# A change to a kernel

A Trainium2 kernel in raw Bass for eight cores. Each change is traced through the code before it is run; then its result is given, and at the end why.

## The inputs

From the reference program:

~~~python
D_MODEL = 1024
BATCH = 8
SEQ = 2048
DEPTH = 4
DEC_BATCH = 128
DEC_SEQ = 4
PAST_LEN = 16384
PAGE_SIZE = 128
EPS = 1e-6
N_A = (DEPTH + 1) // 2
N_B = DEPTH // 2
CHUNK = 128
D_V = 2 * D_MODEL
H_A = 8
HD_A = D_V // H_A
POOL_WINDOWS = (2, 4, 8, 16)
N_POOL_GROUPS = len(POOL_WINDOWS)
GD_B = D_MODEL // N_POOL_GROUPS
POOL_BUF = max(POOL_WINDOWS) - 1
D_FF = 2816
CONV_W = 3
kernel_name = "hybrid_gmlp_pool_convffn_step"
def setup_inputs(seed: int = 0) -> dict:
    key = jax.random.key(seed)
    ks = jax.random.split(key, 20)
    f32 = jnp.float32
    nrm = lambda k, shape, s: jax.random.normal(k, shape, f32) * s
    return {
        "x_prompt": nrm(ks[0], (BATCH, SEQ, D_MODEL), 1.0),
        "x_sample": nrm(ks[1], (DEC_BATCH, DEC_SEQ, D_MODEL), 1.0),
        "state_pool": nrm(ks[2], (N_B, DEC_BATCH, POOL_BUF, D_MODEL), 1.0),
        "state_ffn_conv": nrm(ks[3], (DEPTH, DEC_BATCH, CONV_W - 1, D_FF), 0.5),
        "norm_mix": 1.0 + nrm(ks[4], (DEPTH, D_MODEL), 0.05),
        "norm_ffn": 1.0 + nrm(ks[5], (DEPTH, D_MODEL), 0.05),
        "norm_final": 1.0 + nrm(ks[6], (D_MODEL,), 0.05),
        "w_in_a": nrm(ks[7], (N_A, D_MODEL, 2 * D_V), D_MODEL ** -0.5),
        "g_v_a": 1.0 + nrm(ks[8], (N_A, D_V), 0.05),
        "w_s_a": nrm(ks[9], (N_A, H_A, CHUNK, CHUNK), CHUNK ** -0.5),
        "b_s_a": 1.0 + nrm(ks[10], (N_A, H_A, CHUNK), 0.05),
        "w_out_a": nrm(ks[11], (N_A, D_V, D_MODEL), D_V ** -0.5),
        "w_pool_b": nrm(ks[12], (N_B, N_POOL_GROUPS, GD_B, GD_B), GD_B ** -0.5),
        "scale_b": 1.0 + nrm(ks[13], (N_B, D_MODEL), 0.1),
        "w_gate": nrm(ks[14], (DEPTH, D_MODEL, D_FF), D_MODEL ** -0.5),
        "w_val": nrm(ks[15], (DEPTH, D_MODEL, D_FF), D_MODEL ** -0.5),
        "conv_w": nrm(ks[16], (DEPTH, CONV_W, D_FF), CONV_W ** -0.5),
        "conv_b": nrm(ks[17], (DEPTH, D_FF), 0.01),
        "w_down": nrm(ks[18], (DEPTH, D_FF, D_MODEL), D_FF ** -0.5),
    }
~~~

## The kernel

This version passes the check below. Parts that the changes do not touch are left out, as marked.

~~~python
import numpy as np
from contextlib import ExitStack
import concourse.bass as bass
import concourse.mybir as mybir
from concourse.bass_utils import run_bass_kernel_spmd
F32 = mybir.dt.float32
BF16 = mybir.dt.bfloat16
I32 = mybir.dt.int32
AF = mybir.ActivationFunctionType
ALU = mybir.AluOpType
N_CORES = 8
D = 1024
# ... lines 13 to 17 left out
NG = 2
NP = 1024
NS = 32
NT = NP + NS
TB = [0, 384, 768, 1056]
TW = [384, 384, 288]
KC = 8
# ... lines 25 to 33 left out
def span(c):
    return c * 128, (128 if c < 8 else NS)
def cols(tt):
    return slice(TB[tt], TB[tt + 1])
class Job:
    def __init__(self, name, f):
        self.name = name
        self.f = f
        self.banks = ()
        self.back = ()
    def __getitem__(self, k):
        return self.f[k]
class Plan:
    def __init__(self):
        self.jobs = []
        self.value = {}
        self.num = {}
        self.ready = {}
        self.clock = 0.0
        self.later = []
        self.nlater = 0
        self.tags = set()
# ... lines 56 to 62 stand in the diff
        self.live = []
        self.head = 0
        self.pos = 0
    def up(self, sig, key=None, by=1):
        self.value[sig] = self.value.get(sig, 0) + by
        self.num[sig, key] = self.value[sig]
        return sig, self.value[sig]
    def job(self, name, cost=0.0, **f):
        j = Job(name, f)
        self.jobs.append(j)
        self.clock += cost
        return j
    def at(self, t, fn):
        self.later.append((t, self.nlater, fn))
        self.nlater += 1
        self.later.sort(key=lambda x: (x[0], x[1]))
    def after(self, d, fn):
        self.at(self.clock + d, fn)
# ... lines 81 to 93 left out
    def oldest(self):
        return min((b for b in range(8) if b not in self.held), key=lambda b: self.age[b])
    def oldest_pair(self):
        free = [p for p in PAIRS if p[0] not in self.held and p[1] not in self.held]
# ... lines 98 to 108 stand in the diff
        self.units[key] = self.stream[-1]
    def pump(self):
        while self.pos < len(self.stream):
            u = self.stream[self.pos]
# ... lines 113 to 120 left out
            u["sem"] = f"d_ring{self.pos % NRS}"
# ... lines 122 to 126 left out
            u["landed"] = self.up(u["sem"], u["key"], 16)
            self.live.append(u)
            self.pos += 1
    def ensure(self, key):
        self.pump()
        assert "off" in self.units[key], key
        return self.units[key]
    def release(self, key, signal):
        u = self.units[key]
        u["freed_by"] = signal
# ... lines 137 to 139 left out
def make_plan():
    p = Plan()
    up, after, at = p.up, p.after, p.at
# ... lines 143 to 161 left out
    def load_x(g, c):
        buf, k = ("xq", c - 3) if g == 0 and 3 <= c < 6 else ("xs", c % 3)
        p.job("load_x", g=g, c=c, buf=buf, k=k)
        up(f"d_{buf}{k}", (g, c), 16)
    def h_stat(g, tt):
        p.job("h_stat", g=g, tt=tt)
        for c in range(3 * tt, 3 * tt + 3):
            up("hsq", (g, c))
        up("hst", (g, tt))
    def h_prod(g, tt):
        p.job("h_prod", g=g, tt=tt)
        for c in range(3 * tt, 3 * tt + 3):
            up("hprod", (g, c))
    def h_mm(g, c):
        j = p.job("h_mm", 0.5, g=g, c=c)
        up("hmm", (g, c))
        p.give(j, p.oldest_pair())
        s = up("hcopy", (g, c))
        p.ready[6 * g, c // 3] = s
        p.given_back(j.banks, s)
# ... lines 182 to 184 left out
    def x_turn(g, c, banks=None, stg=False):
        j = p.job("x_turn", 1.15, g=g, c=c, stg=stg)
        s = up("xt", (g, c))
        if stg:
# ... lines 189 to 194 stand in the diff
        p.give(j, p.oldest_pair())
        if g + 1 < NG:
            up("ysq", (g, c))
        p.given_back(j.banks, up("yout", (g, c)))
# ... lines 199 to 201 left out
            up(f"d_y{c % 3}", (g, c), 16)
    def tok_stats(sid, tt, toks, groups, own):
        j = p.job("tok_stats", 0.15 * len(toks), sid=sid, tt=tt, toks=toks, groups=groups, own=own)
        up("tok", (sid, tt))
# ... lines 206 to 215 stand in the diff
            up("ssq", (sid, tt))
            box.append(b)
        def s2():
            p.job("rstd", sid=sid, tt=tt, bank=box[0])
            p.held.remove(box[0])
            p.given_back(box, up("ln", (sid, tt)))
            up("rstd", (sid, tt))
        def s3(i):
            p.job("hn", sid=sid, to=to, tt=tt, gidx=gidx, k0=2 * i)
            up("hn", (to, 2 * i, tt))
# ... lines 226 to 231 stand in the diff
            after(d0 + 3.8 + 1.6 * i, lambda i=i: s3(i))
        after(d0 + 8.6, lambda: s3(3))
    def residual(sid, dc, tt, sq, pl=None):
        up("res", (sid, dc, tt))
        if sq and 2 <= dc < 7:
            up("fold", (sid, dc - 1, tt))
        if sq:
            up("sq", (sid, dc, tt))
        if sq == "pool":
            up("xg", (sid, dc, tt))
    def pool_tile(g, l, sid, tt, done):
# ... lines 243 to 246 left out
        def stats():
            toks = [(i, c * 128, span(c)[1]) for i, c in enumerate(chunks)]
            if tt == 2:
                toks.append((3, NP - 15, 47))
            tok_stats(sid, tt, toks, [(128, 0, 3)] if tt < 2 else [(128, 0, 2), (NS, 2, 3), (47, 3, 4)], False)
            if tt == 2:
                p.job("h47", sid=sid, l=l)
                up("h47", sid)
        def z(c, h):
            jb = p.job("z", 0.45, g=g, l=l, sid=sid, tt=tt, c=c, h=h)
            up("z", (sid, c, h))
            p.give(jb, [p.oldest()])
            p.given_back(jb.banks, up("zc", (sid, c, h)))
        def hist():
# ... lines 261 to 270 left out
        def rows():
# ... lines 272 to 296 left out
    def tile_done(g, l, sid, tt, nxt):
        done = lambda: p.tags.add(("h", sid + 1, tt))
# ... lines 299 to 309 left out
        elif nxt == "ffn":
            std_norm(sid, sid + 1, tt, 4 + l, 2.5, (5, 6, 7), done)
        else:
            pool_tile(g, l + 1, sid, tt, done)
# ... lines 314 to 318 left out
    def conv_turn():
        j = p.job("conv_turn", 0.7, n=ncv[0])
        up("cvt", ncv[0])
        p.give(j, [p.oldest()])
        p.given_back(j.banks, up("as0", ncv[0]))
        ncv[0] += 1
    def conv_out(g, l, sid):
# ... lines 326 to 328 left out
        p.give(j, [p.oldest()])
        p.given_back(j.banks, up("cout", sid))
        for ci in range(3):
            up(f"d_cout{ci}", sid, 16)
    def prompt_out(l, sid):
        j = p.job("prompt_out", 0.25, l=l, sid=sid, free=("d_cout0", p.value["d_cout0"]))
        up("pro", sid)
        p.give(j, [p.oldest()])
        p.given_back(j.banks, up("proc", sid))
        up("d_cout0", ("p", sid), 16)
# ... lines 339 to 345 stand in the diff
        for ci in range(3):
            up(f"d_cin{ci}", "pvf", 16)
            up(f"d_cvb{ci}", "pvf", 16)
    def pvf_turn():
        j = p.job("pvf_turn", 0.7)
        up("pvf_t")
        p.give(j, [p.oldest()])
        p.given_back(j.banks, up("pvf"))
    def one(name, sig, by=1):
        def f():
            p.job(name)
            up(sig, None, by)
        return f
# ... lines 359 to 365 left out
    def ws_turn(sid):
        for hb in range(2):
            j = p.job("ws_turn", 0.9, sid=sid, hb=hb)
            stg_free[1] = up("ws", (sid, hb))
            p.give(j, [p.oldest()])
            p.given_back(j.banks, up("wsf", (sid, hb)))
# ... lines 372 to 486 left out
    def ffn(g, l, sid, nxt):
# ... lines 488 to 537 left out
        if nxt == "final":
# ... lines 539 to 542 left out
            if g + 1 < NG:
                def gmix_load():
# ... lines 545 to 552 left out
                def hm(c):
                    h_mm(g + 1, c)
                    if c % 3 == 2:
                        p.tags.add(("h", sid + 1, c // 3))
                after(0.4, gmix_load)
                for c in range(3):
                    after(5.0, lambda c=c: load_x(g + 1, c))
                for t in range(3):
                    after(16.0 + 18.0 * t, lambda t=t: hs(t))
                for c in range(9):
                    after(25.0 + 18.0 * (c // 3) + 3.0 * (c % 3), lambda c=c: hm(c))
        sq = {"final": "fin" if g == NG - 1 else None, "std": "std", "pool": "pool"}[nxt]
# ... lines 565 to 567 left out
        for dc, tt in order:
            u = p.ensure(("D", g, l, dc))
            jb = p.job("d", TW[tt] / 109.0, u=u, l=l, sid=sid, dc=dc, tt=tt, sq=sq)
            s = up("d", (sid, dc, tt))
            p.give(jb, [p.oldest()])
            residual(sid, dc, tt, sq)
            p.given_back(jb.banks, ("res", p.num["res", (sid, dc, tt)]))
# ... lines 575 to 577 left out
                tile_done(g, l, sid, tt, nxt)
            p.tick()
            if dc < nh and tt == 2:
                p.release(("D", g, l, dc), s)
# ... lines 582 to 625 stand in the diff
        p.job("bias_rows")
        stg_free[0] = up("brow")
    at(44.0, bias_rows)
    at(34.0, pvf_load)
    at(110.0, one("carry", "d_carry", 32))
    at(80.0, one("band_load", "d_band", 16))
    at(52.0, pvf_turn)
    sid = 0
# ... lines 634 to 642 left out
def build_program():
# ... lines 644 to 679 left out
    num, ready = plan.num, plan.ready
    def at(sig, key=None):
        return sig, num[sig, key]
    es = ExitStack()
    with es:
# ... lines 685 to 696 left out
        xT, _, _ = alloc("xT", [128, KC, NT], F32)
        ring, _, _ = alloc("ring", [128, RING // 2], BF16)
        ident, _, _ = alloc("ident", [128, 128], F32)
        identB, _, _ = alloc("identB", [128, 128], BF16)
        maskT, _, _ = alloc("maskT", [128, 128], F32)
        onesb, _, _ = alloc("onesb", [128, 128], BF16)
        epsb, _, _ = alloc("epsb", [128, 1], F32)
# ... lines 704 to 712 left out
        rstd, o_rstd, _ = alloc("rstd", [128, NT], F32)
# ... lines 714 to 716 left out
        nwt, _, _ = alloc("nwt", [128, 2], F32)
# ... lines 718 to 722 left out
        hst, _, _ = alloc("hst", [128, 3, 4], F32)
        hB, _, e_hB = alloc("hB", [128, KC, NT], BF16, cursor[0])
# ... lines 725 to 735 left out
        h47, _, e_h47 = alloc("h47", [128, KC, 47], F32, e_sqb)
# ... lines 737 to 743 left out
        xbuf = {"xs": xs, "xq": xq}
# ... lines 745 to 755 left out
        def pair(b, n=1024):
            return psum[:, b * 512:b * 512 + n]
        sem = {s: es.enter_context(nc.semaphore("s_" + s)) for s in plan.value}
# ... lines 759 to 764 left out
            def wait_ge(self, sig, value):
                if self.seen.get(sig, 0) < value:
                    self.h.wait_ge(sem[sig], value)
                    self.seen[sig] = value
        def xs_slot(g, c):
            return ("xq", c - 3) if g == 0 and 3 <= c < 6 else ("xs", c % 3)
# ... lines 771 to 773 left out
        def tensor_program():
            pe = Engine(nc.tensor)
            mm, tr = nc.tensor.matmul, nc.tensor.transpose
            def bank_free(j):
                for s in j.back:
                    pe.wait_ge(*s)
            def h_mm(j):
                g, c = j["g"], j["c"]
                n = span(c)[1]
                pe.wait_ge(*at("identB"))
                pe.wait_ge(*at("hprod", (g, c)))
                bank_free(j)
                pv = pair(j.banks[0]).rearrange("p (k c) -> p k c", c=128)
                for kc in range(KC):
                    i = mm(pv[:, kc, 0:n], lhsT=ht[0:n, c % 3, kc * 128:(kc + 1) * 128], rhs=identB[0:n, 0:n], start=True, stop=True)
                i.then_inc(sem["hmm"], 1)
            def x_turn(j):
                g, c = j["g"], j["c"]
                n = span(c)[1]
                if j["stg"]:
                    src, k = stg, c % 2
                    pe.wait_ge(*at(f"d_x2{k}", (g, c)))
                else:
                    name, k = xs_slot(g, c)
                    src = xbuf[name]
                    pe.wait_ge(*at(f"d_{name}{k}", (g, c)))
                pe.wait_ge(*at("d_ident"))
                bank_free(j)
                pv = pair(j.banks[0]).rearrange("p (k c) -> p k c", c=128)
# ... lines 803 to 808 stand in the diff
                pe.wait_ge(*at("res", (j["sid"], 7, c // 3)))
                bank_free(j)
                pv = pair(j.banks[0])
                for kc in range(KC):
                    i = tr(pv[0:n, kc * 128:(kc + 1) * 128], xT[:, kc, col0:col0 + n], ident[:])
                i.then_inc(sem["yt"], 1)
            def tok_stats(j):
                sid, tt = j["sid"], j["tt"]
                pe.wait_ge(*at("ones", 0))
                pe.wait_ge(*at("fold", (sid, 5, tt)))
                pe.wait_ge(*at("sq", (sid, 7, tt)))
                bank_free(j)
                for i, t0, n in j["toks"]:
                    for kc in (5, 6, 7):
                        ins = mm(bank(j.banks[0], i, i + 1)[0:n, :], lhsT=sq_of(tt, kc, j["own"])[:, t0 - TB[tt]:t0 - TB[tt] + n],
                                 rhs=onesb[:, 0:1], start=(kc == 5), stop=(kc == KC - 1))
                ins.then_inc(sem["tok"], 1)
            def ssq(j):
                sid, tt, dcs = j["sid"], j["tt"], j["dcs"]
# ... lines 828 to 834 stand in the diff
                i.then_inc(sem["ssq"], 1)
            def pvd_turn(j):
                for n in range(4):
                    pe.wait_ge(*at(f"d_vec{n}"))
                pe.wait_ge(*at("d_ident"))
                bank_free(j)
                for kc in range(KC):
                    i = tr(bank(j.banks[0], kc * 16, kc * 16 + 11), stg[0:11, 1, kc * 128:(kc + 1) * 128], ident[0:11, 0:11])
                i.then_inc(sem["pvd_t"], 1)
            def pvf_turn(j):
# ... lines 845 to 847 left out
                bank_free(j)
                for ci, f0, nf in BLOCKS:
                    i = tr(bank(j.banks[0], f0 * 16, (f0 + nf) * 16), cin[0:nf * 16, ci, :], ident[0:nf * 16, 0:nf * 16])
                i.then_inc(sem["pvf_t"], 1)
            def conv_turn(j):
                for ci in range(3):
                    pe.wait_ge(*at(f"d_cin{ci}", j["n"]))
                bank_free(j)
                for ci, f0, nf in BLOCKS:
                    i = tr(bank(j.banks[0], f0 * 16, (f0 + nf) * 16), cin[0:nf * 16, ci, :], ident[0:nf * 16, 0:nf * 16])
                i.then_inc(sem["cvt"], 1)
            def conv_out(j):
                pe.wait_ge(*at("cst", j["sid"]))
                bank_free(j)
# ... lines 862 to 864 left out
            def prompt_out(j):
                pe.wait_ge("mT", num["mTt", (j["sid"], 2)])
# ... lines 867 to 869 left out
            def ws_turn(j):
                pe.wait_ge(*at("d_ws", j["sid"]))
                pe.wait_ge(*at("d_ident"))
# ... lines 873 to 887 left out
            def v(j):
                c, h = j["c"], j["h"]
                col0, n = span(c)
# ... lines 891 to 914 left out
            def s(j):
                sid, c, jj = j["sid"], j["c"], j["j"]
                k = c % 2
                pe.wait_ge(*at("ones", 0))
# ... lines 919 to 969 left out
            def d(j):
                dc, tt = j["dc"], j["tt"]
                w = wview(j["u"])
                pe.wait_ge("mT", num["mTt", (j["sid"], tt)])
# ... lines 974 to 982 left out
            def z(j):
                sid, tt, c, h = j["sid"], j["tt"], j["c"], j["h"]
                col0, n = span(c)
# ... lines 986 to 990 left out
                for q in range(2):
                    for cc in range(2):
                        kc = 4 * h + 2 * q + cc
                        i = mm(bank(j.banks[0], q * 256, (q + 1) * 256)[0:n, :], lhsT=hB[:, kc, col0:col0 + n], rhs=w[:, kc, :], start=(cc == 0), stop=(cc == 1))
                i.then_inc(sem["z"], 1)
            def hist(j):
# ... lines 997 to 1002 left out
                i.then_inc(sem["hist"], 1)
            def rows(j):
                pe.wait_ge(*at("h47", j["sid"]))
                bank_free(j)
                b = j.banks[0]
                for kc in range(KC):
                    i = tr(psum[0:47, b * 512 + kc * 128:b * 512 + (kc + 1) * 128], h47[:, kc, :], ident[:])
                i.then_inc(sem["rows"], 1)
            def po(j):
# ... lines 1012 to 1017 left out
                elif g > 0:
# ... lines 1019 to 1030 left out
                        mms.append((256, NS, wpv[:, 2 * gi + cc, (ec % 2) * 128:(ec % 2 + 1) * 128], pmB[:, 2 * gi + cc, :]))
                pe.wait_ge(*at("d_band"))
                pe.wait_ge(*at("zc", (sid, c0 + 2, ec // 4)))
                bank_free(j)
# ... lines 1035 to 1041 stand in the diff
                if j.name in work:
                    work[j.name](j)
        def scalar_program():
            a = Engine(nc.scalar)
            act = nc.scalar.activation
            squared = [("hsq", 0)]
            def junk_free():
                a.wait_ge(*squared[0])
            def ident_load(j):
                nc.scalar.dma_start(out=ident[:], in_=c_ident).then_inc(sem["d_ident"], 16)
# ... lines 1052 to 1059 stand in the diff
                    a.wait_ge(*at(f"d_{name}{k}", (g, c)))
                    junk_free()
                    act(out=junk[0:n, :], in_=xbuf[name][0:n, k, :], func=AF.Square, scale=1.0 / 32, accum_out=hst[0:n, 0, i:i + 1]).then_inc(sem["hsq"], 1)
                    squared[0] = at("hsq", (g, c))
            def h_mm(j):
                g, c = j["g"], j["c"]
                col0, n = span(c)
                a.wait_ge(*at("hmm", (g, c)))
                pv = pair(j.banks[0]).rearrange("p (k c) -> p k c", c=128)
                act(out=hB[:, :, col0:col0 + n], in_=pv[:, :, 0:n], func=AF.Copy).then_inc(sem["hcopy"], 1)
            def x_turn(j):
# ... lines 1071 to 1078 stand in the diff
                    n = span(c)[1]
                    a.wait_ge(*at("yt", (g, c)))
                    if c >= 4:
                        a.wait_ge(*at("yout", (g, c - 4)))
                    junk_free()
                    squared[0] = at("ysq", (g, c))
                    act(out=junk[0:n, :], in_=pair(j.banks[0])[0:n, :], func=AF.Square, scale=1.0 / 32, accum_out=vstat[0:n, c % 4, 0:1]).then_inc(sem["ysq"], 1)
            def rstd_(j):
# ... lines 1087 to 1089 left out
                a.wait_ge(*at("ones", 1))
                a.wait_ge(*at("ssq", (sid, tt)))
                act(out=rstd[:, cols(tt)], in_=bank(j["bank"], 0, TW[tt]), func=AF.Ln, bias=epsb[:, 0:1], scale=1.0 / D).then_inc(sem["ln"], 1)
                a.wait_ge(*at("ln", (sid, tt)))
                act(out=rstd[:, cols(tt)], in_=rstd[:, cols(tt)], func=AF.Exp, scale=-0.5).then_inc(sem["rstd"], 1)
            def square(sid, dc, tt, out):
                a.wait_ge(*at("res", (sid, dc, tt)))
                act(out=out, in_=xT[:, dc, cols(tt)], func=AF.Square).then_inc(sem["sq"], 1)
            def o(j):
                square(j["sid"], j["dc"], j["tt"], hB[:, j["dc"], cols(j["tt"])])
            def d(j):
                sid, dc, tt, sq = j["sid"], j["dc"], j["tt"], j["sq"]
                if sq in ("std", "fin"):
                    square(sid, dc, tt, hB[:, dc, cols(tt)])
                elif sq == "pool":
# ... lines 1105 to 1108 left out
                    act(out=hB[:, dc, cols(tt)], in_=xT[:, dc, cols(tt)], func=AF.Copy, scale=pvd[:, dc, j["l"] + 1:j["l"] + 2]).then_inc(sem["xg"], 1)
            def po(j):
                square(j["psid"], j["ec"], j["tt"], hB[:, j["ec"], cols(j["tt"])])
            def z(j):
                sid, tt, c, h = j["sid"], j["tt"], j["c"], j["h"]
                col0, n = span(c)
# ... lines 1115 to 1123 left out
            def hist(j):
                a.wait_ge(*at("hist", j["sid"]))
                act(out=pmB[:, :, :], in_=bank(j.banks[0], 0, KC * NS).rearrange("p (k c) -> p k c", c=NS), func=AF.Copy).then_inc(sem["pmB"], 1)
            def rows(j):
# ... lines 1128 to 1130 left out
                a.wait_ge(*at("rows", sid))
                act(out=stg[0:47, 1, :], in_=pair(j.banks[0])[0:47, :], func=AF.Copy, scale=nws[0:47, 2, 3:4]).then_inc(sem["rowc"], 1)
# ... lines 1133 to 1135 left out
            def conv_turn(j):
# ... lines 1137 to 1163 left out
            def v(j):
# ... lines 1165 to 1174 left out
                act(out=junk[0:n, :], in_=vsb[0:n, hs], func=AF.Square, scale=DV ** -0.5, accum_out=vstat[0:n, c % 2, h:h + 1]).then_inc(sem["vsq"], 1)
# ... lines 1176 to 1182 left out
            def v_samp(j):
# ... lines 1184 to 1190 left out
                act(out=junk[:, 0:512], in_=vsb[:, 0:512], func=AF.Square, scale=DV ** -0.5, accum_out=vstat[:, 0, 0:1]).then_inc(sem["vsq"], 1)
            def conv(j):
# ... lines 1193 to 1195 left out
                if ("fold", (sid - 1, 5, 2)) in num:
# ... lines 1197 to 1203 left out
                elif tt == 0:
                    act(out=bank(b, 0, 2), in_=ident[:, 0:2], func=AF.Copy, scale=0.0)
# ... lines 1206 to 1212 left out
                act(out=cb[:, cu, 0:nt], in_=cb[:, cu, 0:nt], func=AF.Silu).then_inc(sem["silu"], 1)
            def cst_(j):
                sid = j["sid"]
                a.wait_ge(*at("cb", (sid, 65)))
# ... lines 1217 to 1223 stand in the diff
                if j.name == "z":
                    last_z[0] = num["zc", (j["sid"], j["c"], j["h"])]
                if j.name in work:
                    work[j.name](j)
        def vector_program():
            v = Engine(nc.vector)
            tt_, ts_, stt, cp = nc.vector.tensor_tensor, nc.vector.tensor_scalar, nc.vector.scalar_tensor_tensor, nc.vector.tensor_copy
# ... lines 1231 to 1237 left out
            def rsqrt(n, k):
                x, y, t = vstat[0:n, k, 2:3], vstat[0:n, k, 3:4], nwt[0:n, 0:1]
                settle()
                step(ts_(out=y.bitcast(I32), in0=x.bitcast(I32), scalar1=-0.5, scalar2=float(0x5F3759DF), op0=ALU.mult, op1=ALU.add))
                for c in (-3.0, -12.0, -768.0):
# ... lines 1243 to 1245 left out
                    step(stt(out=y, in0=t, scalar=c, in1=y, op0=ALU.add, op1=ALU.mult))
                settle()
                return ts_(out=y, in0=y, scalar1=-1.0 / 8192, scalar2=None, op0=ALU.mult)
            def newton(bf, w):
                x, t, y = (bf[:, i, 0:w] for i in range(3))
                settle()
                step(ts_(out=y.bitcast(I32), in0=x.bitcast(I32), scalar1=-0.5, scalar2=float(0x5F3759DF), op0=ALU.mult, op1=ALU.add))
                for c in (-3.0, -12.0, -768.0):
# ... lines 1254 to 1258 left out
                    step(stt(out=y, in0=t, scalar=c, in1=y, op0=ALU.add, op1=ALU.mult))
                settle()
                return ts_(out=y, in0=y, scalar1=-1.0 / 8192, scalar2=None, op0=ALU.mult)
            def identB_(j):
                v.wait_ge(*at("d_ident"))
                cp(out=identB[:], in_=ident[:]).then_inc(sem["identB"], 1)
            def h_stat(j):
                g, tt = j["g"], j["tt"]
                v.wait_ge(*at("hsq", (g, 3 * tt + 2)))
                step(ts_(out=hst[:, 0, 0:3], in0=hst[:, 0, 0:3], scalar1=EPS, scalar2=None, op0=ALU.add))
                newton(hst, 3).then_inc(sem["hst"], 1)
            def h_prod(j):
                g, tt = j["g"], j["tt"]
                v.wait_ge(*at("hst", (g, tt)))
                v.wait_ge(*at("d_gmix", g))
                for i, c in enumerate(range(3 * tt, 3 * tt + 3)):
                    n = span(c)[1]
                    name, k = xs_slot(g, c)
# ... lines 1277 to 1282 stand in the diff
                pv = pair(j.banks[0])[0:n, :]
                if g + 1 < NG:
                    k = c % 4
                    v.wait_ge(*at("ysq", (g, c)))
                    step(ts_(out=vstat[0:n, k, 2:3], in0=vstat[0:n, k, 0:1], scalar1=EPS, scalar2=None, op0=ALU.add))
# ... lines 1288 to 1298 left out
                stt(out=out, in0=pv, scalar=rs, in1=gfin[0:n, :], op0=ALU.mult, op1=ALU.mult).then_inc(sem["yout"], 1)
            def tok_stats(j):
                sid, tt = j["sid"], j["tt"]
                v.wait_ge(*at("msm0"))
                if j["own"] is False and tt > 0:
                    v.wait_ge(*at("zc", (sid, 3 * tt - 1, 1)))
                v.wait_ge(*at("tok", (sid, tt)))
                for n, c0, c1 in j["groups"]:
                    i = ts_(out=nws[0:n, 0, c0:c1], in0=bank(j.banks[0], c0, c1)[0:n, :], scalar1=1.0 / D, scalar2=EPS, op0=ALU.mult, op1=ALU.add)
                i.then_inc(sem["tokin"], 1)
                v.wait_ge(*at("tokin", (sid, tt)))
                newton(nws, j["groups"][-1][2]).then_inc(sem["nws"], 1)
            def hn(j):
                tt, to = j["tt"], j["to"]
                v.wait_ge(*at("pvd"))
                v.wait_ge(*at("rstd", (j["sid"], tt)))
                for kc in (j["k0"], j["k0"] + 1):
                    stt(out=hB[:, kc, cols(tt)], in0=xT[:, kc, cols(tt)], scalar=pvd[:, kc, j["gidx"]:j["gidx"] + 1], in1=rstd[:, cols(tt)],
                        op0=ALU.mult, op1=ALU.mult).then_inc(sem["hn"], 1)
            def add(sid, dc, tt, b):
                tt_(out=xT[:, dc, cols(tt)], in0=bank(b, 0, TW[tt]), in1=xT[:, dc, cols(tt)], op=ALU.add).then_inc(sem["res"], 1)
            def fold(sid, dc, tt, where, fin):
                acc = fold_acc(tt, fin)
                mine = sq_of(tt, dc, where)
                v.wait_ge(*at("sq", (sid, dc, tt)))
                if dc == 1:
                    i = tt_(out=acc, in0=sq_of(tt, 0, where), in1=mine, op=ALU.add)
                else:
                    v.wait_ge(*at("fold", (sid, dc - 1, tt)))
                    i = tt_(out=acc if dc < 5 else mine, in0=mine, in1=acc, op=ALU.add)
                i.then_inc(sem["fold"], 1)
            def o(j):
                sid, dc, tt = j["sid"], j["dc"], j["tt"]
                if j["again"]:
                    v.wait_ge(*at("xT", (1, 3 * tt + 2)))
                v.wait_ge(*at("o", (sid, dc, tt)))
                add(sid, dc, tt, j.banks[0])
                if 2 <= dc < 7:
                    fold(sid, dc - 1, tt, True, False)
            def d(j):
                sid, dc, tt, sq = j["sid"], j["dc"], j["tt"], j["sq"]
                v.wait_ge(*at("d", (sid, dc, tt)))
                add(sid, dc, tt, j.banks[0])
                if sq and 2 <= dc < 7:
                    fold(sid, dc - 1, tt, sq != "pool", sq == "fin")
            def h47_(j):
                T0 = NP - 15
                v.wait_ge(*at("res", (j["sid"], 7, 2)))
                tt_(out=h47[:, :, :], in0=xT[:, :, T0:NT], in1=pvd[:, :, j["l"]:j["l"] + 1].broadcast_to([128, KC, 47]), op=ALU.mult).then_inc(sem["h47"], 1)
            def po(j):
                ec, tt, jj = j["ec"], j["tt"], j["j"]
                v.wait_ge(*at("po", (j["sid"], ec, tt)))
                stt(out=xT[:, ec, cols(tt)], in0=bank(j.banks[0], 0, TW[tt]), scalar=pvd[:, ec, 9 + jj:10 + jj], in1=xT[:, ec, cols(tt)],
                    op0=ALU.mult, op1=ALU.add).then_inc(sem["res"], 1)
            def pvd_turn(j):
                v.wait_ge(*at("pvd_t"))
                cp(out=pvd[:, :, 0:11], in_=bank(j.banks[0], 0, 128).rearrange("p (k c) -> p k c", c=16)[:, :, 0:11]).then_inc(sem["pvd"], 1)
            def pvf_turn(j):
# ... lines 1357 to 1366 left out
            def sel_(j):
# ... lines 1368 to 1372 left out
                cp(out=sel[:, 1:4, :], in_=sel[:, 0, :].unsqueeze(1).broadcast_to([128, 3, 32])).then_inc(sem["sel"], 1)
# ... lines 1374 to 1401 left out
            def stat_samp(j):
                sid = j["sid"]
                v.wait_ge(*at("samp", sid))
                ts_(out=vstat[:, 0, 2:3], in0=bank(j.banks[0], 0, 1), scalar1=EPS, scalar2=None, op0=ALU.add).then_inc(sem["sampin"], 1)
# ... lines 1406 to 1418 left out
            def s(j):
                sid, c = j["sid"], j["c"]
                col0, n = span(c)
                v.wait_ge(*at("gelu", (sid, 15, c // 3)))
                v.wait_ge(*at("s", (sid, c)))
                if c < 8:
                    s_in, uv = psum[:, DV:2 * DV].rearrange("p (a b) -> p a b", b=128), UB[:, :, col0:col0 + n]
                else:
                    s_in = psum[:, DV:2 * DV].rearrange("p (u x) -> p u x", x=512)[:, :, 0:4 * NS].rearrange("p u (q t) -> p u q t", t=NS)
                    uv = UB[:, :, col0:col0 + n].rearrange("p (u q) t -> p u q t", q=4)
                tt_(out=uv, in0=s_in, in1=uv, op=ALU.mult).then_inc(sem["su"], 1)
            def conv(j):
# ... lines 1431 to 1436 left out
                step(stt(out=c, in0=bank(b, 1, 1 + npr), scalar=w[1], in1=c, op0=ALU.mult, op1=ALU.add))
                settle()
                i0 = stt(out=c, in0=bank(b, 0, npr), scalar=w[0], in1=c, op0=ALU.mult, op1=ALU.add)
# ... lines 1440 to 1443 left out
                step(stt(out=cv, in0=ASb[:, fc, :, 1:5], scalar=w[1], in1=cv, op0=ALU.mult, op1=ALU.add))
                settle()
                stt(out=cv, in0=ASb[:, fc, :, 0:4], scalar=w[0], in1=cv, op0=ALU.mult, op1=ALU.add)
                cp(out=convhist[:, l, fc, :], in_=bank(b, npr, npr + 2)).then_inc(sem["conv"], 1)
            def prod(j):
                sid, i, fc, tt = j["sid"], j["i"], j["fc"], j["tt"]
                nt, cu = TW[tt], i % 4
# ... lines 1451 to 1457 stand in the diff
                if j.name in work:
                    work[j.name](j)
        def gpsimd_program():
            q = Engine(nc.gpsimd)
            dma = nc.gpsimd.dma_start
            def start(j):
                nc.gpsimd.memset(onesb[:], 1.0).then_inc(sem["ones"], 1)
                nc.gpsimd.memset(epsb[:], EPS).then_inc(sem["ones"], 1)
                nc.gpsimd.memset(hst[:], 1.0).then_inc(sem["ones"], 1)
# ... lines 1467 to 1475 stand in the diff
                    q.wait_ge(*u["freed"])
                src = weights[u["name"]][u["idx"]].rearrange("(k p) f -> p k f", p=128)[:, :, u["c0"]:u["c0"] + u["cw"]]
                dma(out=wview(u), in_=src).then_inc(sem[u["sem"]], 16)
# ... lines 1479 to 1487 left out
            work = dict(start=start, wload=wload, hist_load=hist_load, setup_pool=setup_pool, band_load=band_load)
            for j in plan.jobs:
                if j.name in work:
                    work[j.name](j)
        def sync_program():
            sp = Engine(nc.sync)
# ... lines 1494 to 1496 left out
            def load_x(j):
                g, c, k = j["g"], j["c"], j["k"]
                if g == 0 and c >= 6:
                    sp.wait_ge(*plan.units["U", 0, 0, 0]["landed"])
                    sp.wait_ge(*at("xt", (0, c - 6)))
                elif g > 0 and c < 3:
                    sp.wait_ge("mT", num["mTt", (5, 2)])
                    sp.wait_ge(*at("cvo", 5))
                elif g > 0:
# ... lines 1506 to 1514 stand in the diff
                    dma(out=stg[a:b, 1, :], in_=src).then_inc(sem[f"d_vec{i}"], 16)
            def x_load(j):
                g, c = j["g"], j["c"]
                sp.wait_ge(*j["free"])
                dma(out=stg[0:span(c)[1], c % 2, :], in_=x_rows(g, c)).then_inc(sem[f"d_x2{c % 2}"], 16)
            def y_turn(j):
                g, c = j["g"], j["c"]
                n = span(c)[1]
                dst = y_prompt[g * NP + c * 128:g * NP + c * 128 + 128, :] if c < 8 else y_sample[g * NS:(g + 1) * NS, :]
                sp.wait_ge(*at("yout", (g, c)))
# ... lines 1525 to 1528 left out
            def rows(j):
                jj, sq0 = j["j"], j["g"] * 8
                sp.wait_ge(*at("rowc", j["sid"]))
# ... lines 1532 to 1534 left out
            def conv_load(j):
                r0, n = j["g"] * 16, j["n"]
                if n > 0:
                    sp.wait_ge(*at("cvt", n - 1))
                else:
                    sp.wait_ge(*at("pvf_t"))
                for ci, f0, nf in BLOCKS:
                    dma(out=cin[0:nf * 16, ci, :], in_=state_ffn[j["l"], r0:r0 + 16, f0 * 128:(f0 + nf) * 128].rearrange("r (f c) -> f r c", c=128)).then_inc(sem[f"d_cin{ci}"], 16)
            def conv_out(j):
                r0 = j["g"] * 16
                sp.wait_ge(*at("cout", j["sid"]))
                for ci, f0, nf in BLOCKS:
                    dma(out=conv_sample[j["l"], r0:r0 + 16, f0 * 128:(f0 + nf) * 128].rearrange("r (f c) -> f r c", c=128), in_=cout[0:nf * 16, ci, :]).then_inc(sem[f"d_cout{ci}"], 16)
            def prompt_out(j):
                sp.wait_ge(*at("proc", j["sid"]))
# ... lines 1550 to 1562 left out
                    dma(out=stg[32 * n:32 * n + 1, 0, 512:576].rearrange("o (j h i) -> o j h i", h=8, i=4),
                        in_=b_s_a.rearrange("j (h i) -> j h i", i=128)[:, :, 0:4].unsqueeze(0)).then_inc(sem[f"d_bias{4 + n}"], 16)
            def mask_load(j):
                dma(out=maskT[:], in_=c_maskT).then_inc(sem["d_mask"], 16)
# ... lines 1567 to 1573 stand in the diff
            def ws_load(j):
                sp.wait_ge(*j["free"])
                dma(out=stg[:, 1, :].rearrange("p (h j) -> p h j", j=128), in_=w_s_a[j["j"]].rearrange("h i j -> i h j")).then_inc(sem["d_ws"], 16)
            def msm_load(j):
                sid = j["sid"]
                sp.wait_ge(*at("msm0"))
                if ("msmp", sid - 3) in num:
                    sp.wait_ge(*at("msmp", sid - 3))
                sp.wait_ge(*at("wsf", (sid, 1)))
                for s in range(8):
                    dma(out=msmf[4 * s:4 * s + 4, :, 4 * s:4 * s + 4], in_=wsf[0:4, :, 0:4]).then_inc(sem["d_msm"], 16)
            def v_out(j):
                sr0 = j["g"] * NS
                sp.wait_ge(*at("vout", j["sid"]))
                for u in range(4):
                    dma(out=gmlp_v[j["j"], sr0:sr0 + NS, u * 512:(u + 1) * 512], in_=stg[32 * u:32 * u + 32, 0, 0:512]).then_inc(sem["d_vout"], 16)
            def gfin_load(j):
                sp.wait_ge(*at("hn", (j["sid"], 7, 2)))
                dma(out=gfin[:], in_=norm_final[0].partition_broadcast(128)).then_inc(sem["d_gfin"], 16)
            work = dict(load_x=load_x, gmix_load=gmix_load, vec_load=vec_load, x_load=x_load, y_turn=y_turn, rows=rows, conv_load=conv_load, conv_out=conv_out,
                        prompt_out=prompt_out, pvf_load=pvf_load, carry=carry, bias_load=bias_load, mask_load=mask_load, gvb_load=gvb_load, ws_load=ws_load,
                        msm_load=msm_load, v_out=v_out, gfin_load=gfin_load)
            for j in plan.jobs:
                if j.name in work:
                    work[j.name](j)
            for s, total in plan.value.items():
                if s.startswith("d_"):
                    sp.wait_ge(s, total)
# ... lines 1602 to 1607 left out
def _consts():
    ident = np.eye(128, dtype=np.float32)
# ... lines 1610 to 1629 left out
def make_in_maps(inputs, n_cores=N_CORES):
    f = lambda a: np.ascontiguousarray(np.asarray(a, dtype=np.float32))
    ident, maskT, band = _consts()
# ... lines 1633 to 1644 left out
    sp = f(inputs["state_pool"]); sf = f(inputs["state_ffn_conv"])
# ... lines 1646 to 1654 left out
def assemble(results, n_cores=N_CORES):
# ... lines 1656 to 1661 left out
    cp = np.stack(g("ffn_conv_prompt"), axis=1)
# ... lines 1663 to 1669 left out
~~~

## The check

Each version is built for the chip and then run in the instruction-level simulator with its race detector on. The run must end, and the outputs must be finite and agree with the reference within bounds. A version can fail by a data race, a semaphore race, a deadlock, NaN or inf, wrong values, a read of memory that it has not written, or a refusal by the build. The simulator fills memory that was never written with NaN and refuses most reads of bytes that still belong to an earlier tile.

## Change 1, to the kernel above

~~~diff
--- before.py
+++ after.py
@@ -56,7 +56,7 @@
         self.age = [0] * 8
         self.ages = 0
         self.held = set()
-        self.bank_back = [None] * 8
+        self.bank_back = [()] * 8
         self.units = {}
         self.stream = []
         self.retired = []
@@ -98,11 +98,11 @@
         return min(free, key=lambda p: max(self.age[p[0]], self.age[p[1]]))
     def give(self, j, banks):
         j.banks = tuple(banks)
-        j.back = tuple(self.bank_back[b] for b in banks if self.bank_back[b] is not None)
+        j.back = tuple(s for b in banks for s in self.bank_back[b])
         self.touch(*banks)
-    def given_back(self, banks, signal):
+    def given_back(self, banks, *signals):
         for b in banks:
-            self.bank_back[b] = signal
+            self.bank_back[b] = signals
         self.touch(*banks)
     def unit(self, key, name, idx, c0, cw, nk):
         self.stream.append(dict(key=key, name=name, idx=idx, c0=c0, cw=cw, nk=nk, nb=nk * cw * 2))
@@ -189,6 +189,13 @@
             stg_free[c % 2] = s
         p.give(j, banks or p.oldest_pair())
         p.given_back(j.banks, up("xT", (g, c)))
+    def x_in(g, c):
+        j = p.job("x_in", 1.15, g=g, c=c)
+        up("xt", (g, c))
+        p.give(j, p.oldest_pair())
+        up("xTb", (g, c))
+        up("xsqa", (g, c))
+        p.given_back(j.banks, up("xT", (g, c)), up("xsq", (g, c)))
     def y_turn(g, c, sid):
         j = p.job("y_turn", 1.7, g=g, c=c, sid=sid, free=stg_free[c % 2] if g + 1 < NG else None)
         up("yt", (g, c))
@@ -206,10 +213,10 @@
         p.give(j, [p.oldest()])
         p.given_back(j.banks, up("tokin", (sid, tt)))
         up("nws", (sid, tt))
-    def std_norm(sid, to, tt, gidx, d0, dcs, done):
+    def norm_steps(sid, to, tt, gidx, dcs, done, src=None):
         box = []
         def s1():
-            j = p.job("ssq", 0.16 * len(dcs), sid=sid, tt=tt, dcs=dcs)
+            j = p.job("ssq", 0.16 * len(dcs), sid=sid, tt=tt, dcs=dcs, src=src or ("sq", p.num["sq", (sid, 7, tt)]))
             b = p.oldest()
             p.held.add(b)
             p.give(j, [b])
@@ -226,6 +233,9 @@
             p.ready[to, tt] = up("hn", (to, 2 * i + 1, tt))
             if i == 3:
                 done()
+        return s1, s2, s3
+    def std_norm(sid, to, tt, gidx, d0, dcs, done, src=None):
+        s1, s2, s3 = norm_steps(sid, to, tt, gidx, dcs, done, src)
         after(d0, s1)
         after(d0 + 1.5, s2)
         for i in range(3):
@@ -339,7 +349,7 @@
     def pvd_turn():
         j = p.job("pvd_turn", 0.0)
         stg_free[1] = up("pvd_t")
-        p.give(j, [7])
+        p.give(j, [p.oldest()])
         p.given_back(j.banks, up("pvd"))
     def pvf_load():
         p.job("pvf_load")
@@ -582,44 +592,37 @@
     p.job("start")
     for k in range(3):
         up("ones", k)
+    up("warm")
     for c in range(3):
         load_x(0, c)
     one("ident_load", "d_ident", 16)()
-    p.job("gmix_load", g=0, sid=0)
-    up("d_gmix", 0, 16)
+    p.job("vec_load")
+    for i in range(4):
+        up(f"d_vec{i}", None, 16)
     for c in range(3, 6):
         load_x(0, c)
     p.pump()
-    p.job("vec_load")
-    for i in range(4):
-        up(f"d_vec{i}", None, 16)
-    one("identB", "identB")()
-    h_stat(0, 0)
-    h_prod(0, 0)
-    h_stat(0, 1)
-    for c in range(3):
-        h_mm(0, c)
-    h_prod(0, 1)
-    for c in range(6):
-        x_turn(0, c)
+    def x_norm(tt):
+        return ("x", 0), 0, tt, 0
+    def x_src(tt):
+        return "xsq", p.num["xsq", (0, 3 * tt + 2)]
+    def first_tag(tt):
+        return lambda: p.tags.add(("h", 0, tt))
+    for tt in range(2):
+        for c in range(3 * tt, 3 * tt + 3):
+            x_in(0, c)
+        if tt == 0:
+            pvd_turn()
+        s1, s2, s3 = norm_steps(*x_norm(tt), range(KC), first_tag(tt), x_src(tt))
+        s1()
+        s2()
+        for i in range(4):
+            s3(i)
     for c in range(6, 9):
         load_x(0, c)
-    h_mm(0, 3)
-    p.tags.add(("h", 0, 0))
-    def first_mm(c):
-        h_mm(0, c)
-        if c % 3 == 2:
-            p.tags.add(("h", 0, c // 3))
-    for c in (4, 5):
-        after(1.2 * (c - 3), lambda c=c: first_mm(c))
-    def third():
-        h_stat(0, 2)
-        h_prod(0, 2)
-    after(8.0, third)
-    for c in range(6, 9):
-        after(16.5 + 1.3 * (c - 6), lambda c=c: first_mm(c))
-        after(20.5 + 1.3 * (c - 6), lambda c=c: x_turn(0, c))
-    at(20.0, pvd_turn)
+        after(7.5 + 1.4 * (c - 6), lambda c=c: x_in(0, c))
+    after(11.0, lambda: std_norm(*x_norm(2), 0.0, range(KC), first_tag(2), x_src(2)))
+    one("identB", "identB")()
     at(22.0, one("setup_pool", "msm0", 2))
     at(30.0, bias_load)
     def bias_rows():
@@ -803,6 +806,17 @@
                 for kc in range(KC):
                     i = tr(pv[:, kc, 0:n], src[0:n, k, kc * 128:(kc + 1) * 128], ident[0:n, 0:n])
                 i.then_inc(sem["xt"], 1)
+            def x_in(j):
+                g, c = j["g"], j["c"]
+                n = span(c)[1]
+                name, k = xs_slot(g, c)
+                pe.wait_ge(*at(f"d_{name}{k}", (g, c)))
+                pe.wait_ge(*at("d_ident"))
+                bank_free(j)
+                pv = pair(j.banks[0]).rearrange("p (k c) -> p k c", c=128)
+                for kc in range(KC):
+                    i = tr(pv[:, kc, 0:n], xbuf[name][0:n, k, kc * 128:(kc + 1) * 128], ident[0:n, 0:n])
+                i.then_inc(sem["xt"], 1)
             def y_turn(j):
                 g, c = j["g"], j["c"]
                 col0, n = span(c)
@@ -828,7 +842,7 @@
                 pe.wait_ge(*at("ones", 0))
                 if len(dcs) < KC:
                     pe.wait_ge(*at("fold", (sid, 5, tt)))
-                pe.wait_ge(*at("sq", (sid, 7, tt)))
+                pe.wait_ge(*j["src"])
                 bank_free(j)
                 for dc in dcs:
                     i = mm(bank(j.banks[0], 0, TW[tt]), lhsT=onesb[:], rhs=hB[:, dc, cols(tt)], start=(dc == dcs[0]), stop=(dc == dcs[-1]))
@@ -1035,7 +1049,7 @@
                 for n, (off, wd, lt, rh) in enumerate(mms):
                     i = mm(bank(j.banks[0], off, off + wd), lhsT=lt, rhs=rh, start=(n == 0), stop=(n == len(mms) - 1), skip_group_check=True)
                 i.then_inc(sem["po"], 1)
-            work = dict(h_mm=h_mm, x_turn=x_turn, y_turn=y_turn, tok_stats=tok_stats, ssq=ssq, pvd_turn=pvd_turn, pvf_turn=pvf_turn, conv_turn=conv_turn,
+            work = dict(h_mm=h_mm, x_turn=x_turn, x_in=x_in, y_turn=y_turn, tok_stats=tok_stats, ssq=ssq, pvd_turn=pvd_turn, pvf_turn=pvf_turn, conv_turn=conv_turn,
                         conv_out=conv_out, prompt_out=prompt_out, ws_turn=ws_turn, u=u, v=v, v_samp=v_samp, stat_samp=stat_samp, s=s, o=o, gate=gate, val=val,
                         d=d, z=z, hist=hist, rows=rows, po=po)
             for j in plan.jobs:
@@ -1052,8 +1066,8 @@
             def h_stat(j):
                 g, tt = j["g"], j["tt"]
                 a.wait_ge(*at("ones", 2))
-                if (g, tt) != (0, 0):
-                    a.wait_ge(*at("hst", (g, tt - 1) if tt else (g - 1, 2)))
+                if tt > 0:
+                    a.wait_ge(*at("hst", (g, tt - 1)))
                 for i, c in enumerate(range(3 * tt, 3 * tt + 3)):
                     n = span(c)[1]
                     name, k = xs_slot(g, c)
@@ -1071,8 +1085,20 @@
                 g, c = j["g"], j["c"]
                 col0, n = span(c)
                 a.wait_ge(*at("xt", (g, c)))
+                a.wait_ge(*at("xT", (0, 8)))
                 pv = pair(j.banks[0]).rearrange("p (k c) -> p k c", c=128)
                 act(out=xT[:, :, col0:col0 + n], in_=pv[:, :, 0:n], func=AF.Copy).then_inc(sem["xT"], 1)
+            def x_in(j):
+                g, c = j["g"], j["c"]
+                col0, n = span(c)
+                a.wait_ge(*at("xt", (g, c)))
+                pv = pair(j.banks[0]).rearrange("p (k c) -> p k c", c=128)
+                act(out=hB[:, 0:4, col0:col0 + n], in_=pv[:, 0:4, 0:n], func=AF.Square).then_inc(sem["xsqa"], 1)
+                a.wait_ge(*at("xTb", (g, c)))
+                act(out=hB[:, 4:8, col0:col0 + n], in_=pv[:, 4:8, 0:n], func=AF.Square).then_inc(sem["xsq"], 1)
+            def start(j):
+                a.wait_ge(*at("ones", 1))
+                act(out=nwt[:, 0:1], in_=epsb[:, 0:1], func=AF.Ln).then_inc(sem["warm"], 1)
             def y_turn(j):
                 g, c = j["g"], j["c"]
                 if g + 1 < NG:
@@ -1217,7 +1243,7 @@
                 a.wait_ge(*at("mT", (sid, 64)))
                 act(out=cst[:, :].rearrange("p (f s r) -> p f s r", s=8, r=2), in_=ASb[:, :, :, 4:6], func=AF.Copy).then_inc(sem["cst"], 1)
             last_z = [0]
-            work = dict(ident_load=ident_load, h_stat=h_stat, h_mm=h_mm, x_turn=x_turn, y_turn=y_turn, rstd=rstd_, o=o, d=d, po=po, z=z, hist=hist, rows=rows,
+            work = dict(start=start, ident_load=ident_load, h_stat=h_stat, h_mm=h_mm, x_turn=x_turn, x_in=x_in, y_turn=y_turn, rstd=rstd_, o=o, d=d, po=po, z=z, hist=hist, rows=rows,
                         zl=zl_copy, conv_turn=conv_turn, conv_out=conv_out, prompt_out=prompt_out, bias_rows=bias_rows, u=u, v=v, vstat=vstat_, v_samp=v_samp,
                         conv=conv, prod=prod, cst=cst_)
             for j in plan.jobs:
@@ -1277,6 +1303,14 @@
                     if c >= 3:
                         v.wait_ge(*at("hmm", (g, c - 3)))
                     stt(out=ht[0:n, i, :], in0=xbuf[name][0:n, k, :], scalar=hst[0:n, 2, i:i + 1], in1=gmix[0:n, :], op0=ALU.mult, op1=ALU.mult).then_inc(sem["hprod"], 1)
+            def x_in(j):
+                g, c = j["g"], j["c"]
+                col0, n = span(c)
+                v.wait_ge(*at("xt", (g, c)))
+                pv = pair(j.banks[0]).rearrange("p (k c) -> p k c", c=128)
+                cp(out=xT[:, 4:8, col0:col0 + n], in_=pv[:, 4:8, 0:n]).then_inc(sem["xTb"], 1)
+                v.wait_ge(*at("xsqa", (g, c)))
+                cp(out=xT[:, 0:4, col0:col0 + n], in_=pv[:, 0:4, 0:n]).then_inc(sem["xT"], 1)
             def y_turn(j):
                 g, c = j["g"], j["c"]
                 n = span(c)[1]
@@ -1451,7 +1485,7 @@
                 v.wait_ge(*at("val", (sid, i)))
                 v.wait_ge(*at("silu", (sid, i)))
                 tt_(out=mT[:, fc, cols(tt)], in0=cb[:, cu, 0:nt], in1=bank(j["bank"], 0, nt), op=ALU.mult).then_inc(sem["mT"], 1)
-            work = dict(identB=identB_, h_stat=h_stat, h_prod=h_prod, y_turn=y_turn, tok_stats=tok_stats, hn=hn, o=o, d=d, h47=h47_, po=po, pvd_turn=pvd_turn,
+            work = dict(identB=identB_, x_in=x_in, h_stat=h_stat, h_prod=h_prod, y_turn=y_turn, tok_stats=tok_stats, hn=hn, o=o, d=d, h47=h47_, po=po, pvd_turn=pvd_turn,
                         pvf_turn=pvf_turn, ws_turn=ws_turn, sel=sel_, spread=spread, vb=vb_, vstat=vstat_, vb_samp=vb_samp, stat_samp=stat_samp, v_out=v_out,
                         s=s, conv=conv, prod=prod)
             for j in plan.jobs:
@@ -1467,9 +1501,7 @@
             def wload(j):
                 u = j["u"]
                 if u["key"] == ("U", 0, 0, 0):
-                    q.wait_ge(*at("d_xs2", (0, 2)))
-                elif u["key"] == ("U", 0, 0, 1):
-                    q.wait_ge(*at("d_xq2", (0, 5)))
+                    q.wait_ge(*at("d_xq1", (0, 4)))
                 elif u["key"] == ("U", 0, 0, 2):
                     q.wait_ge(*plan.units["U", 0, 0, 1]["landed"])
                 if u["freed"]:
@@ -1506,9 +1538,8 @@
                     sp.wait_ge(*at("hprod", (g, c - 3)))
                 dma(out=xbuf[j["buf"]][0:span(c)[1], k, :], in_=x_rows(g, c)).then_inc(sem[f"d_{j['buf']}{k}"], 16)
             def gmix_load(j):
-                if j["g"] > 0:
-                    sp.wait_ge(*at("rows", 4))
-                    sp.wait_ge(*at("po", (4, 7, 2)))
+                sp.wait_ge(*at("rows", 4))
+                sp.wait_ge(*at("po", (4, 7, 2)))
                 dma(out=gmix[:], in_=norm_mix[0].partition_broadcast(128)).then_inc(sem["d_gmix"], 16)
             def vec_load(j):
                 for i, (src, a, b) in enumerate(((norm_mix, 0, 4), (norm_ffn, 4, 8), (norm_final, 8, 9), (scale_b, 9, 11))):
@@ -1567,7 +1598,7 @@
             def gvb_load(j):
                 sid = j["sid"]
                 if sid == 6 or sid == 0:
-                    sp.wait_ge(*at("hmm", (0, 5)))
+                    sp.wait_ge(*at("xt", (0, 5)))
                 if sid > 0:
                     sp.wait_ge(*at("d", (sid - 1, 7, 2)))
                 dma(out=gvb[:], in_=g_v_a[j["j"]].partition_broadcast(128)).then_inc(sem["d_gvb"], 16)
~~~

### Trace

1. The hunks in order.
- `bank_back` now holds tuples of signals; `give` flattens them and `given_back` takes several.
- Plan `x_in`: one bank pair; semaphores xt, xTb, xsqa, xT, xsq.
- `std_norm` is split into `norm_steps` plus timing; `ssq` carries `src`.
- `pvd_turn` takes the oldest bank instead of 7.
- The opening schedule: group 0's h_stat/h_prod/h_mm/x_turn go, x_in and a norm per tile come; `warm` is added.
- Tensor: `x_in` transposes; `ssq` waits on `j["src"]`; work table.
- Scalar: h_stat's hst wait, x_turn's wait on xT (0,8), `x_in` squares into hB, `start` writes nwt; work table.
- Vector: `x_in` copies into xT; work table.
- GpSimd: weight loads wait on d_xq1. Sync: gmix_load's and gvb_load's waits.

2. Bank bookkeeping. A one-signal caller gives `signals = ((sig, value),)`, and `for s in j.back: pe.wait_ge(*s)` unpacks each pair. `x_in` hands back both xT and xsq, the last read by each engine. Since `()` is the empty start, the first users wait on nothing. This closes.

3. PSUM collision in `x_in`? `pair(b)` has 1024 fp32 columns viewed as 8 by 128, so kc 0..3 fill the first 2 KiB bank and kc 4..7 the second. Scalar reads 0:4 while Vector reads 4:8. Scalar then has `a.wait_ge(*at("xTb", (g, c)))` before 4:8, and Vector has `v.wait_ge(*at("xsqa", (g, c)))` before 0:4. The two never share a bank, and each waits on a signal the other raises without needing its own second half, so there is no cycle. For c=8, n=32 keeps the same split. Operands are legal: PSUM to SBUF on both engines.

4. Semaphores with two writers. xT is raised by Vector for chunks 0..8 of group 0 (values 1..9) and by Scalar in x_turn for group 1. The new line `a.wait_ge(*at("xT", (0, 8)))` holds Scalar until 9. xt is raised only by TensorE. hn keeps its single Vector writer. No semaphore race here.

5. Loads and waits. Sync issues chunks 0..2, vec_load, 3..5, then 6..8, which wait on the first U unit's landing and xt(0, c-6). That unit now waits on d_xq1 (0,4), already issued. No cycle. TensorE alone reads xs and xq in group 0, so xt protects slot reuse. gvb_load now waits on xt(0,5), the last read of xq; what gvb overlaps is left out, so nothing is claimed. The removed group 0 hst key is matched by `if tt > 0`. gmix_load is now run only for group 1.

6. `start` on Scalar reads epsb after `at("ones", 1)`, value 2, the memset of epsb. Its nwt byte is later overwritten by Vector in rsqrt, first after the vsq of a later Scalar instruction. ScalarE is strict FIFO, so this closes.

7. hB squares. `ssq` for tt=0 waits on xsq of (0,2) and sums eight kc; `len(dcs) < KC` is false, so no fold is needed. hn then overwrites hB, but only after rstd, which follows ssq. This closes.

8. hn's read of xT. The stt reads `xT[:, kc, cols(tt)]`, now written by Vector itself. The Trainium skill's VectorE page says that the drain does not make a same-engine read-after-write safe and that a semaphore or an intervening op is needed. The kernel agrees: it puts `settle()` between dependent Vector steps, and `fold` and `h_prod` wait on Vector's own fold and hst. Which wait covers the xT copy before hn?

9. Tile 0. Vector order: x_in 0, 1, 2, pvd_turn, hn. hn first does `v.wait_ge(*at("pvd"))`. pvd is raised by a Vector copy issued after the xT copies, and VectorE's queue is strict FIFO, so its completion stands behind theirs; in tile 2 the code's conv likewise raises its signal only on the trailing cp. Tile 0 closes on the pvd wait.

10. Tile 1. Vector order: x_in 3, 4, 5, then hn at once. The pvd wait is now skipped, since `seen` already holds it. The remaining wait is rstd (("x",0), 1). Traced back: Exp waits on ln, Ln waits on ssq, ssq waits on xsq(0,5), and the xsq(0,5) square waits on xTb(0,5). xTb(0,5) is Vector's copy of kc 4:8. The copy of kc 0:4, `cp(out=xT[:, 0:4, ...]).then_inc(sem["xT"], 1)`, comes after it and waits only on xsqa. Nothing on the chain waits for xT(0,5).

11. Does a bank wait supply it? With free pairs taken by age, x_in 0..2 take three pairs, pvd_turn and the first ssq the two banks of the fourth. Bank 7, say, is touched again at ln, then x_in 3..5 reuse the first three pairs. The second ssq takes the oldest bank, the one pvd_turn used, whose back signal is pvd. Whatever the order of PAIRS, x_in 5's banks are the newest and are not chosen. The latest xT that TensorE has waited on there is (0,2), through x_in 5's bank_free.

12. What Scalar waits on: xt, xsq's own chain, ones; in the printed lines x_turn alone waits for xT, and it runs in group 1. Lines 1087 to 1089 of rstd_ are left out and are not guessed at. So hn with k0=0 reads kc 0 and 1 of columns 640..767, written by the immediately preceding Vector instruction, with no semaphore between them. In the other norms each square waits on `res`, so rstd covers the xT write; here the squares come from PSUM and that link is missing.

13. Would the values suffer? Eight matmuls, Ln and Exp lie between, so the copy has likely landed; the defect is an absent order, not visible wrong numbers. Tile 2 has the same shape, with other Vector work possibly between x_in 8 and hn.

14. Weighing. PSUM sharing, bank return, semaphore writers and load order close. The open access is hn's read of xT kc 0..3 after Vector's own copy, in tile 1 and likely in tile 2, which holds on every schedule because the instruction streams are fixed. A race detector that demands waits for same-engine dependencies, as settle() suggests, should report it first. The forecast is a data race.

Verdict before the run: it fails with a data race (chance of passing: 27 in 100).

### Result

The version failed with a data race.

~~~text
RaceCondition: Single-core race (core 0)
READ(xT_43) without proper synchronization with prior op WRITE(xT_43) which is DVE instruction #21, but this READ is only synchronized with DVE instructions through #20.
Prior Instruction I-26969 : DVE TensorCopy out=[dt.float32@xT_43_set+640:[[8448, 128], [1056, 4], [1, 128]]] in=[dt.float32@psum_set+2048:[[4096, 128], [1, 512]]]  update:S[s_xT]++1
Current Instruction I-26971 : DVE TensorScalarPtr out=[dt.bfloat16@hB_70_set+384:[[8448, 128], [1, 384]]] in=[dt.float32@xT_43_set+384:[[8448, 128], [1, 384]], dt.float32@pvd_50_set:[[96, 128], [1, 1]], dt.float32@rstd_59_set+384:[[1056, 128], [1, 384]]] op0=AluOpType.mult reverse0=False op1=AluOpType.mult reverse1=False apply_transpose=False is_tensor_scalar_addr=False is_scalar_tensor_tensor=True is_tensor_tensor_scan=False negate_second_output=False  update:S[s_hn]++1
~~~

## Trying a fix

Steps 10 to 12 found this. The message's write at xT+640 is x_in 5's copy of kc 0:4, DVE #21; the read is tile 1's first hn. rstd covers only #20, the xTb copy. Waiting for xT in hn supplies the order, for tile 2 as well.

~~~diff
--- before.py
+++ after.py
@@ -1346,4 +1346,6 @@
                 tt, to = j["tt"], j["to"]
                 v.wait_ge(*at("pvd"))
+                if j["sid"] == ("x", 0):
+                    v.wait_ge(*at("xT", (0, 3 * tt + 2)))
                 v.wait_ge(*at("rstd", (j["sid"], tt)))
                 for kc in (j["k0"], j["k0"] + 1):
~~~

The three opening tiles wait for xT 3, 6 and 9, each raised by an earlier Vector copy, so no cycle arises. Later adds inherit the order. Scalar's group 1 increments stand behind xT 9, so no semaphore race is added. The main risk is a second fault that this early stop hid, in buffers sharing space whose layout is left out or in group 1's changed loads; a pass remains more likely. Chance of passing: 77 in 100.

The patched version passed the check.

The pass confirms that the added wait on xT closes the reported read and that no second fault was hidden behind it in this check; the patched version was not run on a chip. It cures the fault and gives up no part of the change: `hn` needs those copies anyway. In tile 0 the wait adds no order, since pvd already stands behind xT 3. The run did not test tile 2's wait alone.

## Why change 1 failed

The deciding rule, that same-engine order on VectorE is no data fence, comes from the message and the Trainium skill's VectorE page.

Before the change the opening tiles had no `hn`: `h_prod` scaled rows from the load buffers and `h_mm` filled hB, so xT was not read there.

On a chip the skill calls such a read unsafe without a semaphore, but here a Scalar square, eight matmuls, Ln and Exp delay the read, so actual stale data is unclear (not run).

The trace in hindsight. Steps 8 to 12 decided it, and the message bears them out. Step 11's bank argument fits the message: psum +2048 is bank 4, in the third pair if the pairs run in order. Step 9's closing of tile 0 fits too, since the first report is in tile 1. Step 13's tile 2 was neither reported nor tested alone, and its other Vector work stands partly in left-out lines; the patched version orders it in any case, since all three opening tiles wait for xT. Its "the copy has likely landed" is an estimate, not run. Step 6 rested partly on left-out callers of `rsqrt`; step 12 rightly left lines of `rstd_` open, and the message shows they gave no cover.

To carry over. When an intermediate result, such as a norm's squares, is taken from another source than the stored tile, check that some wait of the tile's consumer still covers the store, directly or through a later instruction's signal, even when its own Vector engine made the store. Trace each of its waits back to the exact increment that it covers.
